# A change to a kernel

A Trainium2 kernel in raw Bass. Each change is traced through the code before it is run; then its result is given, and at the end why.

## The inputs

From the reference program:

~~~python
D_MODEL = 1024
BATCH = 1
SEQ = 1024
DEPTH = 1
N_META = 16
D_MIX = D_MODEL
LRU_WIDTH = D_MIX // 2
LRU_HEADS = 8
LRU_HEAD_DIM = LRU_WIDTH // LRU_HEADS
LRU_CONV = 4
LRU_C = 8.0
MLA_HEADS = 8
QK_NOPE = 64
QK_ROPE = 32
QK_DIM = QK_NOPE + QK_ROPE
V_DIM = (D_MIX - LRU_WIDTH) // MLA_HEADS
Q_LORA = 256
KV_LORA = 128
ROPE_THETA = 10000.0
Q_BLOCK = 128
D_FF = 2816
FFN_CONV = 3
EPS = 1e-6
NEG_INF = -1e30
IN_COLS = 2 * LRU_WIDTH + Q_LORA + KV_LORA + QK_ROPE
kernel_name = "hymba_rglru_mla_convglu_encoder"
_drawn_inputs = setup_inputs
def setup_inputs(seed: int = 0) -> dict:
    key = jax.random.key(seed)
    ks = jax.random.split(key, 32)
    f32 = jnp.float32
    def nrm(k, shape, fan_in):
        return jax.random.normal(k, shape, f32) * (fan_in ** -0.5)
    def gain(k, shape):
        return 1.0 + 0.02 * jax.random.normal(k, shape, f32)
    L = DEPTH
    a0 = jax.random.uniform(ks[10], (L, 2, LRU_WIDTH), f32, 0.9, 0.999)
    return {
        "x": jax.random.normal(ks[0], (BATCH, SEQ, D_MODEL), f32),
        "meta_tokens": jax.random.normal(ks[1], (N_META, D_MODEL), f32),
        "norm_mix_g": gain(ks[2], (L, D_MODEL)),
        "w_in": nrm(ks[3], (L, D_MODEL, IN_COLS), D_MODEL),
        "conv_lru_w": nrm(ks[4], (L, LRU_CONV, LRU_WIDTH), LRU_CONV),
        "conv_lru_b": 0.01 * jax.random.normal(ks[5], (L, LRU_WIDTH), f32),
        "lru_w_a": nrm(ks[6], (L, 2, LRU_HEADS, LRU_HEAD_DIM, LRU_HEAD_DIM), LRU_HEAD_DIM),
        "lru_b_a": 0.1 * jax.random.normal(ks[7], (L, 2, LRU_WIDTH), f32),
        "lru_w_x": nrm(ks[8], (L, 2, LRU_HEADS, LRU_HEAD_DIM, LRU_HEAD_DIM), LRU_HEAD_DIM),
        "lru_b_x": 0.1 * jax.random.normal(ks[9], (L, 2, LRU_WIDTH), f32),
        "lru_lambda": jnp.log(a0) - jnp.log1p(-a0),
        "lru_gate_g": gain(ks[11], (L, LRU_WIDTH)),
        "q_latent_g": gain(ks[12], (L, Q_LORA)),
        "w_uq": nrm(ks[13], (L, Q_LORA, MLA_HEADS * QK_DIM), Q_LORA),
        "kv_latent_g": gain(ks[14], (L, KV_LORA)),
        "w_ukv": nrm(ks[15], (L, KV_LORA, MLA_HEADS * (QK_NOPE + V_DIM)), KV_LORA),
        "q_norm_g": gain(ks[16], (L, QK_DIM)),
        "k_norm_g": gain(ks[17], (L, QK_DIM)),
        "mla_out_g": gain(ks[18], (L, MLA_HEADS * V_DIM)),
        "w_out": nrm(ks[19], (L, D_MIX, D_MODEL), D_MIX),
        "norm_ffn_g": gain(ks[20], (L, D_MODEL)),
        "w_ffn_up": nrm(ks[21], (L, D_MODEL, 2 * D_FF), D_MODEL),
        "conv_ffn_w": nrm(ks[22], (L, FFN_CONV, D_FF), FFN_CONV),
        "conv_ffn_b": 0.01 * jax.random.normal(ks[23], (L, D_FF), f32),
        "w_ffn_down": nrm(ks[24], (L, D_FF, D_MODEL), D_FF),
    }
def setup_inputs(seed=0):
    import zlib
    import numpy as np
    out = dict(_drawn_inputs(seed))
    spreads = {}
    factors = {'lru_b_a': 4.846,
     'lru_b_x': 3.138,
     'lru_gate_g': 5.191,
     'q_latent_g': 5.53,
     'kv_latent_g': 3.043,
     'q_norm_g': 5.045,
     'k_norm_g': 5.48,
     'mla_out_g': 5.512,
     'norm_ffn_g': 5.176,
     'conv_ffn_b': 8.0}
    for name, (base, spread) in spreads.items():
        noise = np.random.default_rng([zlib.crc32(name.encode()), seed]).standard_normal(out[name].shape)
        drawn = base * np.exp(spread * noise) if base else spread * noise
        out[name] = __import__('jax').numpy.asarray(drawn.astype(out[name].dtype))
    for name, factor in factors.items():
        out[name] = (out[name] * factor).astype(out[name].dtype)
    return out
~~~

## The kernel

This version passes the check below. Parts that the changes do not touch are left out, as marked.

~~~python
from contextlib import ExitStack
import numpy as np
import concourse.bass as bass
from concourse import mybir
F32 = mybir.dt.float32
F32R = mybir.dt.float32r
ACT = mybir.ActivationFunctionType
ALU = mybir.AluOpType
AX = mybir.AxisListType
P = 128
D = 1024
KD = D // P
# ... lines 13 to 15 left out
XT = SEQ // P
NT = XT + 1
# ... lines 18 to 21 left out
HEADS = 8
NOPE, ROPE = 64, 32
QK = NOPE + ROPE
VD = 64
# ... lines 26 to 33 left out
COLS = {}
# ... lines 35 to 69 left out
WORDS = 57048
VW = 2 * VD + 2
M_V = M_A
M_QK = M_V + NT * HEADS * VW
M_2 = M_QK + NT * 2 * HEADS * QK
def constants(place):
    c = {}
    at = M_SMALL
    for name, shape in [("ident", (P,)), ("par", (NCOL,)), ("sp2", (LF * 2,)), ("sp4n", (LF * 2,)), ("hb", (LF * 4,)),
                        ("ones", (P,)), ("gqk", (2, QK)), ("rope_c", (NT, ROPE)), ("rope_s", (NT, ROPE)),
                        ("lam_t", (6, LF * 2)), ("stat", (2, 64))]:
# ... lines 81 to 98 left out
NQ, NKV = HEADS * QK, HEADS * (NOPE + VD)
M_UQ = M_GW
M_UKV = M_UQ + 4 * NQ
assert M_WR + 6 * KD * P <= M_2 and M_UKV + 2 * NKV <= M_XC1 and M_KPE + T <= WORDS
def front_phase(nc, place, con, yl, qk, v, bank, dram, sem):
    par, ident, ones, stat = con["par"], con["ident"], con["ones"], con["stat"]
# ... lines 105 to 111 left out
    xc = [place(f"xc{b}", at, (T,)) for b, at in enumerate((M_XC0, M_XC1))]
    xc_h, xc_l = place("xc_h", M_XCS, (T,), F32R), place("xc_l", M_XCS + T, (T,), F32R)
    A, X, W = ([place(f"lru_{name}{d}", M_LRU + T * (3 * d + i), (T,)) for d in range(2)]
               for i, name in enumerate("axw"))
# ... lines 116 to 123 left out
    x_ss, x_r = stat[:, 0, 0:NT], stat[:, 0, 16:16 + NT]
    uq_h = place("uq_h", M_UQ, (2, NQ), F32R)
    uq_raw, uq_l = place("uq_raw", M_UQ + 2 * NQ, (2, NQ)), place("uq_l", M_UQ + 2 * NQ, (2, NQ), F32R)
# ... lines 127 to 129 left out
    qsq = place("q_sq", at, (HEADS, QK)); at += NQ
    ksq = place("k_sq", at, (HEADS, NOPE)); at += HEADS * NOPE
# ... lines 132 to 150 left out
        return LOAD_CH if (kind, f) in (("x", 0), ("c", 0)) else CH
# ... lines 152 to 157 left out
    def units_of(kind, f):
        if kind == "G":
            return [(kind, f, d, w, c) for d in range(2) for w in range(2) for c in range(3)]
        return [(kind, f, c) for c in range(1 if kind == "st" else len(chunks(kind, f)))]
    first_units = [(kind, 0, c) for c in range(len(LOAD_CH)) for kind in "xc"]
    later_units = [u for t in order for u in units_of(*t)]
    later_units.insert(later_units.index(("g", 1, 0)) + 1, ("st", 0, 0))
    units = first_units + later_units
    at_unit = {u: n for n, u in enumerate(units)}
    shared = later_units.index(("g", 0, 0))
    ST_BANK = (4 + shared) % 8
    rest = [u for u in later_units[shared:] if u[0] != "st"]
    bank_no = [n % 4 for n in range(len(first_units))] + [(4 + n) % 8 for n in range(shared)] +\
              [ST_BANK if u[0] == "st" else (ST_BANK + 1 + rest.index(u) % 7) % 8 for u in later_units[shared:]]
# ... lines 172 to 174 left out
    dve_reads = [u for u in units if u[0] in ("c", "st")]
    c_units = [u for u in units if u[0] == "c"]
    def ps(u):
        return bank(bank_no[at_unit[u]])
# ... lines 179 to 182 left out
    def wait_read(eng, u):
        if u in act_reads:
            eng.wait_ge(sem["read_act"], act_reads.index(u) + 1)
        else:
            eng.wait_ge(sem["read_dve"], dve_reads.index(u) + 1)
# ... lines 188 to 193 left out
    def tp(j):
        return bank(4 + 2 * (j % 2), 2).rearrange("p (k n) -> p k n", k=KD)
    def rows(i):
        return token_rows(i)[0]
# ... lines 198 to 200 left out
    st_ps = ps(("st", 0, 0))[:, 0:NT * ST].rearrange("p (i n) -> p i n", n=ST)
    PARTS = [(P, slice(0, XT)), (META, slice(XT, NT))]
    def q_ps(i):
        return bank(2 * (i % 2), 2).rearrange("p (b x) -> p b x", b=2)[:, :, 0:NQ // 2]
    def q_heads(i):
        return q_ps(i).rearrange("p b (h d) -> p b h d", d=QK)
    def kv_ps(i):
        return bank(4 + 2 * (i % 2), 2)
    def kv_heads(i):
        return kv_ps(i).rearrange("p (h d) -> p h d", d=NOPE + VD)
    def by_bank(ap):
        return ap.rearrange("p (b h) d -> p b h d", b=2)
    def sync(sp):
# ... lines 214 to 233 left out
        sp.dma_start(ident, dram["ident"]).then_inc(sem["ident_in"], 16)
        load_x(0)
        load_x(1)
        sp.dma_start(mix_g, dram["mix_g"].unsqueeze(0).broadcast_to([P, D])).then_inc(sem["mix_g_in"], 16)
# ... lines 238 to 265 left out
    def gpsimd(pool):
# ... lines 267 to 286 left out
        g = con["gqk"][:, :, NOPE:QK].unsqueeze(1).broadcast_to((P, NT, 2, ROPE))
        cs = con["rope_c"].unsqueeze(2).broadcast_to((P, NT, 2, ROPE))
        sn = con["rope_s"].unsqueeze(2).broadcast_to((P, NT, 2, ROPE))
        pool.wait_ge(sem["con_in"], 48)
        wait_tile(pool, ("st", 0))
# ... lines 292 to 313 left out
        for i in range(NT):
            n, b = rows(i), i % 2
            pool.wait_ge(sem["roped"], 3 * i + 3)
            nc.gpsimd.tensor_tensor(ra[b][0:n], ra[b][0:n], rp[b][0:n], ALU.add).then_inc(sem["rope_sum"], 1)
            pool.wait_ge(sem["head_rstd"], i + 1)
            rq, rk = (stat[0:n, b, 32 + 8 * w:40 + 8 * w].unsqueeze(2).broadcast_to((n, HEADS, ROPE)) for w in range(2))
            x = qk[0:n, i, :].rearrange("p (g h d) -> p g h d", g=2, d=QK)[:, :, :, NOPE:QK]
            nc.gpsimd.tensor_tensor(x[:, 1], kr[0:n, i].unsqueeze(1).broadcast_to((n, HEADS, ROPE)), rk, ALU.mult)
            pool.wait_ge(sem["rope_sum"], i + 1)
            nc.gpsimd.tensor_tensor(x[:, 0], ra[b][0:n], rq, ALU.mult).then_inc(sem["rope_done"], 1)
    def scalar(act):
        link = chain(act, sem["act_link"])
        def high_w(n):
            cols = ROPE if tiles[n][0] == "k" else P
            act.wait_ge(sem["w_in"][n % 3], 16 * (n // 3 + 1))
            nc.scalar.activation(w_h[n % 3][:, :, 0:cols], w_raw[n % 3][:, :, 0:cols], ACT.Copy).then_inc(sem["w_hi"], 1)
        def high_gw(f):
            act.wait_ge(sem["gw_in"], 16 * (f + 1))
            nc.scalar.activation(gw_h, gw_raw, ACT.Copy).then_inc(sem["gw_hi"], 1)
# ... lines 333 to 343 left out
        def high_x(j):
            n, t0 = LOADS[j]
            act.wait_ge(sem["x_t"], j + 1)
            nc.scalar.activation(xn_h[:, :, t0:t0 + n], tp(j)[:, :, 0:n], ACT.Copy).then_inc(sem["x_hi"], 1)
        def read_x(f, c):
# ... lines 349 to 354 left out
            nc.scalar.activation(xpad[:, 2 + c0:2 + c0 + cn], ps(("x", f, c))[:, 0:cn], ACT.Copy)\
              .then_inc(sem["read_act"], 1)
        def read_c(k, c):
# ... lines 358 to 362 left out
            nc.scalar.activation(c_h[:, k, c0:c0 + cn], x, ACT.Copy, scale=g).then_inc(sem["c_hi"], 1)
        def high_xc(f):
# ... lines 365 to 368 left out
            nc.scalar.activation(xc_h, xc[f % 2], ACT.Copy).then_inc(sem["xc_hi"], 1)
        def gates(f):
            for d in range(2):
                if f:
                    act.wait_ge(sem["scanned"], 2 * (f - 1) + d + 1)
                for w, out in ((0, A[d]), (1, X[d])):
                    hb = con["hb"][:, 4 * f + 2 * d + w:4 * f + 2 * d + w + 1]
                    for c, (c0, cn) in enumerate(CH):
                        wait_unit(act, ("G", f, d, w, c))
                        nc.scalar.activation(out[:, c0:c0 + cn], ps(("G", f, d, w, c))[:, 0:cn], ACT.Tanh,
                                             bias=hb, scale=0.5).then_inc(sem["read_act"], 1)
        def decay(f, between):
# ... lines 381 to 384 left out
            for d in range(2):
                nc.scalar.activation(W[d], A[d], ACT.Tanh, bias=p2[d], scale=p2[d]).then_inc(sem["w_tanh"], 1)
# ... lines 387 to 390 left out
            for d in range(2):
                nc.scalar.activation(A[d], A[d], ACT.Exp, bias=n4[d], scale=n4[d]).then_inc(sem["a_exp"], 1)
        def gelu(f):
            if f:
                act.wait_ge(sem["y_lru"], f)
            for c, (c0, cn) in enumerate(CH):
# ... lines 397 to 402 left out
        nc.scalar.activation(con["lam_t"][:, 1, :], con["lam_t"][:, 0, :], ACT.Exp, scale=-1.0).then_inc(sem["lam_e"], 1)
# ... lines 404 to 453 left out
        high_w(7)
        for c in range(3):
            read_x(3, c)
        for c in range(3):
            read_c(2, c)
        high_w(8)
        gates(2)
        high_xc(3)
        decay(2, lambda: high_gw(3))
        high_w(9)
        for c, (c0, cn) in enumerate(CH):
            wait_unit(act, ("k", 0, c))
            nc.scalar.activation(kpe_fm[:, c0:c0 + cn], ps(("k", 0, c))[0:ROPE, 0:cn], ACT.Copy)\
              .then_inc(sem["read_act"], 1)
        gelu(0)
        high_w(10)
        gates(3)
        decay(3, lambda: high_w(11))
        wait_tile(act, ("st", 0))
        for n, ts in PARTS:
            nc.scalar.activation(psq[0:n, ts], st_ps[0:n, ts, 16:16 + ROPE], ACT.Square).then_inc(sem["pe_sq"], 1)
        for n, ts in PARTS:
            nc.scalar.activation(kpe[0:n, ts], st_ps[0:n, ts, 16:16 + ROPE], ACT.Copy).then_inc(sem["kpe_tm"], 1)
        act.wait_ge(sem["uq_in"], 16)
        nc.scalar.activation(uq_h, uq_raw, ACT.Copy).then_inc(sem["uq_hi"], 1)
        act.wait_ge(sem["ukv_in"], 16)
        nc.scalar.activation(ukv_h, ukv_raw, ACT.Copy).then_inc(sem["ukv_hi"], 1)
        for f in range(1, LF):
            gelu(f)
        act.wait_ge(sem["kv_var"], 2)
        for n, ts in PARTS:
            nc.scalar.activation(r_kv[0:n, ts], r_kv[0:n, ts], ACT.Sqrt).then_inc(sem["kv_std"], 1)
        def head_std(i):
# ... lines 487 to 499 stand in the diff
            if i:
# ... lines 501 to 508 stand in the diff
            else:
                act.wait_ge(sem["k_summed"], i)
            nc.scalar.activation(ksq[0:n], kv_heads(i)[0:n, :, 0:NOPE], ACT.Square, scale=r_kv[0:n, i:i + 1])\
              .then_inc(sem["k_squares"], 1)
            vt = v[0:n, i, :].rearrange("p (h d) -> p h d", h=HEADS)
            nc.scalar.activation(vt[:, :, VD:2 * VD], kv_heads(i)[0:n, :, NOPE:], ACT.Copy, scale=r_kv[0:n, i:i + 1])\
              .then_inc(sem["v_hi"], 1)
            head_std(i)
    def vector(dve):
        link = chain(dve, sem["dve_link"])
        def low_w(n):
            cols = ROPE if tiles[n][0] == "k" else P
            dve.wait_ge(sem["w_hi"], n + 1)
            nc.vector.tensor_tensor(w_l[n % 3][:, :, 0:cols], w_raw[n % 3][:, :, 0:cols], f32(w_h[n % 3][:, :, 0:cols]),
                                    ALU.subtract).then_inc(sem["w_lo"], 1)
        def low_gw(f):
            dve.wait_ge(sem["gw_hi"], f + 1)
            nc.vector.tensor_tensor(gw_l, gw_raw, f32(gw_h), ALU.subtract).then_inc(sem["gw_lo"], 1)
        def var_x(j):
            n, _ = LOADS[j]
            dve.wait_ge(sem["x_sq"], j + 1)
            nc.vector.tensor_scalar(x_ss[0:n, j:j + 1], x_ss[0:n, j:j + 1], 1.0 / D, EPS, ALU.mult, ALU.add)\
              .then_inc(sem["x_var"], 1)
        def scale_x(j):
            n, _ = LOADS[j]
            dve.wait_ge(sem["x_std"], j + 1)
            link(nc.vector.reciprocal(x_r[0:n, j:j + 1], x_ss[0:n, j:j + 1]))
            if j == 0:
                dve.wait_ge(sem["mix_g_in"], 16)
            if j >= 2:
                dve.wait_ge(sem["x_t"], j - 1)
            nc.vector.scalar_tensor_tensor(out=xn[j % 2][0:n], in0=x_of(j), scalar=x_r[0:n, j:j + 1], in1=mix_g[0:n],
                                           op0=ALU.mult, op1=ALU.mult).then_inc(sem["xn"], 1)
# ... lines 542 to 553 left out
        def low_c(k, c):
            c0, cn = chunk(("c", k, c))
            g = col("q_g", k) if k < 2 else col("kv_g", 0)
            dve.wait_ge(sem["c_hi"], c_units.index(("c", k, c)) + 1)
# ... lines 558 to 665 left out
        for p, (n, ts) in enumerate(PARTS):
# ... lines 667 to 686 left out
        def rope_parts(i):
            n, b = rows(i), i % 2
# ... lines 689 to 691 left out
            x = q_heads(i)[0:n, :, :, NOPE:QK]
            c, s = (w[0:n, i, 0].unsqueeze(1).unsqueeze(1).broadcast_to((n, 2, HEADS // 2, ROPE)) for w in (cg, sg))
            p = by_bank(rp[b][0:n])
            nc.vector.tensor_tensor(by_bank(ra[b][0:n]), x, c, ALU.mult).then_inc(sem["roped"], 1)
            nc.vector.tensor_tensor(p[:, :, :, 0:half], x[:, :, :, half:], s[:, :, :, 0:half], ALU.mult)\
              .then_inc(sem["roped"], 1)
            nc.vector.tensor_tensor(p[:, :, :, half:], x[:, :, :, 0:half], s[:, :, :, half:], ALU.mult)\
              .then_inc(sem["roped"], 1)
        def sum_q(i):
            st = stat[0:rows(i), i % 2]
            dve.wait_ge(sem["q_squares"], i + 1)
            nc.vector.tensor_reduce(st[:, 16:24], qsq[0:rows(i)], AX.X, ALU.add).then_inc(sem["q_summed"], 1)
        def sum_k(i):
            st = stat[0:rows(i), i % 2]
            dve.wait_ge(sem["k_squares"], i + 1)
            nc.vector.tensor_reduce(st[:, 24:32], ksq[0:rows(i)], AX.X, ALU.add).then_inc(sem["k_summed"], 1)
        def head_var(i):
            n = rows(i)
            st = stat[0:n, i % 2]
            dve.wait_ge(sem["q_summed"], i + 1)
            nc.vector.tensor_scalar(st[:, 16:24], st[:, 16:24], 1.0 / QK, v_q[0:n, i:i + 1], ALU.mult, ALU.add)\
              .then_inc(sem["head_var"], 1)
            dve.wait_ge(sem["k_summed"], i + 1)
            nc.vector.tensor_scalar(st[:, 24:32], st[:, 24:32], v_pe[0:n, i:i + 1], 1.0 / QK, ALU.add, ALU.mult)\
              .then_inc(sem["head_var"], 1)
        def low_v(i):
            n = rows(i)
            dve.wait_ge(sem["v_hi"], i + 1)
            vt = v[0:n, i, :].rearrange("p (h d) -> p h d", h=HEADS)
            nc.vector.scalar_tensor_tensor(out=vt[:, :, 0:VD], in0=kv_heads(i)[0:n, :, NOPE:], scalar=r_kv[0:n, i:i + 1],
                                           in1=f32(vt[:, :, VD:2 * VD]), op0=ALU.mult, op1=ALU.subtract)
        def scale(i):
            n, b = rows(i), i % 2
            st = stat[0:n, b]
            dve.wait_ge(sem["head_std"], i + 1)
            if i >= 2:
# ... lines 728 to 737 stand in the diff
                                           op0=ALU.mult, op1=ALU.mult).then_inc(sem["kv_read"], 1)
        for i in range(NT):
            rope_parts(i)
            sum_q(i)
            sum_k(i)
            head_var(i)
            low_v(i)
            scale(i)
    def tensor(pe):
        def free_bank(u):
            n = at_unit[u]
            before = last_user(bank_no[n], n)
            if before:
                wait_read(pe, before)
            elif bank_no[n] >= 4:
                pe.wait_ge(sem["x_lo"], NL)
        def transpose_x(j):
            n, _ = LOADS[j]
            if j == 0:
                pe.wait_ge(sem["ident_in"], 16)
            pe.wait_ge(sem["xn"], j + 1)
            if j >= 2:
                pe.wait_ge(sem["x_lo"], j - 1)
            for k in range(KD):
                ins = nc.tensor.transpose(tp(j)[:, k, 0:n], xn[j % 2][0:n, P * k:P * k + P], ident[0:n, 0:n])
            ins.then_inc(sem["x_t"], 1)
        def project(u):
            kind, f, c = u
            n = tiles.index((kind, f))
            m = ROPE if kind == "k" else P
            c0, cn = chunk(u)
            if c == 0:
                pe.wait_ge(sem["w_lo"], n + 1)
            free_bank(u)
# ... lines 772 to 780 left out
        def gate_products(f):
            pe.wait_ge(sem["gw_lo"], f + 1)
            pe.wait_ge(sem["xc_lo"], f + 1)
            for u in units_of("G", f):
# ... lines 785 to 790 left out
                n = units_of("G", f).index(u)
                if ("G", f, n) in ST_AFTER:
                    statistics(ST_AFTER[("G", f, n)])
        def statistics(i):
            if i == 0:
# ... lines 796 to 798 left out
                free_bank(("st", 0, 0))
            st = st_ps[0:rows(i), i]
            for k in range(2):
                nc.tensor.matmul(st[:, 0:2], csq[:, k, tok(i)], ones[:, 0:2], start=k == 0, stop=k == 1)
            nc.tensor.matmul(st[:, 2:4], csq[:, 2, tok(i)], ones[:, 0:2], start=True, stop=True)
            ins = nc.tensor.transpose(st[:, 16:16 + ROPE], kpe_fm[:, tok(i)], ident[0:ROPE, 0:ROPE])
            if i == XT:
                ins.then_inc(sem["unit_done"], 1)
        def warm(n):
            if n == 0:
                pe.wait_ge(sem["ident_in"], 16)
            for _ in range((10, 0, 4, 5)[n]):
                nc.tensor.matmul(bank(3)[:, 0:P], ident, ident, start=True, stop=True)
# ... lines 812 to 821 left out
        for kind, f in order:
# ... lines 823 to 832 left out
        for i in range(NT):
            n = rows(i)
            if i < 2:
                free_banks(2 * i)
            else:
                pe.wait_ge(sem["q_scaled"], i - 1)
            for b in range(2):
                cols = slice(b * NQ // 2, (b + 1) * NQ // 2)
# ... lines 841 to 846 left out
            else:
                pe.wait_ge(sem["kv_read"], i - 1)
# ... lines 849 to 877 left out
def attention_out_phase(nc, place, con, qk, v, yl, ym, res_t, x_h, x_l, up_raw, s_h, s_l, halo, bank, dram, sem):
# ... lines 879 to 904 left out
    ident = con["ident"]
    def s_ps(g):
        return bank(2 * (g % 2), 2)
    o_ps = bank(4, 2)
    PREPARE = {0: ("tq0", "", "", "tq1"), 1: ("", "tk0", "", ""), 2: ("tk1", "", "a0", "a1"), 3: ("a2", "a3", "a4", "tm"),
               4: ("a5", "x0", "a6", "a7"), 5: ("a8", "x1", "a9", "a10"), 6: ("a11", "x2", "a12", "a13"),
               7: ("a14", "a15", "am", "r"), 8: ("", "", "", "")}
    FIRST = dict(PREPARE)
    FIRST.update({4: ("a5", "", "a6", "a7"), 5: ("a8", "", "a9", "a10"), 6: ("a11", "", "a12", "a13"), 8: ("x0", "x1", "x2", "")})
# ... lines 914 to 917 left out
    def side_jobs(h, s):
        places = [None] * 4
        for plan, head in [(FIRST if h < 0 else PREPARE, h + 1), (META_QUERIES, h), (LRU_SUMS, h)]:
            if 0 <= head < HEADS and not (plan is META_QUERIES and h != END) and not (plan is LRU_SUMS and h != END - 2):
                for i, kind in enumerate(plan.get(s, NONE)):
# ... lines 923 to 928 left out
    number = {j: n for n, j in enumerate(jobs)}
    first = len([j for s in range(SLOTS) for j in side_jobs(-1, s) if j])
    BY_ACT = {"r", "x0", "x1", "x2"}
    LOWS = [("tq0", 0), ("tq1", 0), ("tk0", 0), ("tk1", 0)]
    full = [place(f"qk_full{n}", WORDS - 8 - 512 * (n + 1), (512,), parts=QK) for n in range(len(LOWS))]
    assert M_Z <= WORDS - 8 - 512 * len(LOWS)
    def by_act(j):
        return j[0] in BY_ACT or j in LOWS
    HIGH = {"tq0": 1, "tq1": 1, "tk0": 1, "tk1": 1, "tm": 2, "xt": 1, "xo": 1}
    def side_of(j):
        n = number[j]
        if n >= first - 3 and n < first:
            return bank(4 + (n - first + 3) % 2, 1)
        return bank([6, 7, 2, 3, 0, 1][n % 6] if n < first else 6 + (n - first) % 2, 1)
    def before(j):
# ... lines 944 to 948 left out
        return jobs[n - 2:n - 1] if n > first + 1 else [("r", 0), ("am", 0)]
    def hi_upto(j):
        return sum(HIGH.get(i[0], 0) for i in jobs[:number[j]])
    def wait_read(eng, j):
        same = [i for i in jobs[:number[j] + 1] if by_act(i) == by_act(j)]
        eng.wait_ge(sem["side_read_act" if by_act(j) else "side_read_dve"], len(same))
    gain = {w: con["par"][0:QK, COLS["qk_g"] + i:COLS["qk_g"] + i + 1] for i, w in enumerate("qk")}
# ... lines 956 to 963 left out
    def rows(g):
        return P if g % SLOTS < XT else META
    G = HEADS * SLOTS
    def recip_row(eng, h):
# ... lines 968 to 974 left out
        eng.dma_start(rb, dram["recip"].unsqueeze(0).broadcast_to([VD, SEQ])).then_inc(sem["recip_in"], 16)
# ... lines 976 to 1008 left out
    ymeta_h, ymeta_l = (place(f"y_meta_{n}", con["late"] + 304 + 16 * b, (KD, 2), F32R) for b, n in enumerate("hl"))
    par, ones = con["par"], con["ones"]
    stat = con["stat"].rearrange("p a b -> p (a b)")
    r_y, ss2, r2 = [stat[:, NT * w:NT * w + NT] for w in range(2)], stat[:, 32:32 + NT], stat[:, 48:48 + NT]
# ... lines 1013 to 1027 left out
    def y_count(kind, j):
        n = ORDER.index((kind, j)) + 1
        return n + len([1 for k, _ in ORDER[:n] if k in "XT"])
    def upto(kind, t):
        return XT + 1 + GROUPS.index((kind, t)) + 1
# ... lines 1033 to 1048 left out
    side_x, side_y = side_of(("xt", END)), side_of(("xo", END))
# ... lines 1050 to 1066 left out
    def block_ps(n):
        return bank(4 + n % 4)
# ... lines 1069 to 1121 left out
    def gpsimd(pool):
# ... lines 1123 to 1129 left out
        for n, j in enumerate(LOWS):
# ... lines 1131 to 1133 left out
            settle(nc.gpsimd.tensor_tensor(lo[:, cs], full[n], f32(hi[0:QK, cs]), ALU.subtract))
# ... lines 1135 to 1140 left out
        for kind, j in ORDER:
            pieces = y_pieces(kind, j)
            for m, (y, high, low_part) in enumerate(pieces):
# ... lines 1144 to 1147 left out
        n = out_rows(i)
        act.wait_ge(sem["h_done"], upto("B", t))
        if t == XT:
            act.wait_ge(sem["wo_mm"], ALL)
        elif t >= 2:
            p = t // 2 - 1
            act.wait_ge(sem["hn_t"], NB * p + (5 if t % 2 else 2))
            act.wait_ge(sem["tok_sum"], 4 * p + 4)
        nc.scalar.activation(hn_of(t)[0:n], res(i)[0:n], ACT.Square, accum_out=ss2[0:n, t:t + 1]).then_inc(sem["h_sq"], 1)
    def std_h(act, t):
        n = out_rows(second[t])
        act.wait_ge(sem["h_var"], t + 1)
        nc.scalar.activation(ss2[0:n, t:t + 1], ss2[0:n, t:t + 1], ACT.Sqrt).then_inc(sem["h_std"], 1)
    def high_h(act, n):
        act.wait_ge(sem["hn_t"], n + 1)
        if n == 0:
            act.wait_ge(sem["wo_mm"], XT + 1)
        if n == 2 * NB:
            act.wait_ge(sem["y_lo"], Y_ALL)
            act.wait_ge(sem["wo_mm"], upto("M", XT))
        nc.scalar.activation(piece(x_h, n), block_ps(n), ACT.Copy).then_inc(sem["hn_hi"], 1)
    def scalar(act):
        def job(j):
            kind, h = j
            b = h % 2
            side = side_of(j)
            if kind in HIGH or kind in BY_ACT:
                act.wait_ge(sem["side_done"], number[j] + 1)
            if kind[:2] in ("tq", "tk"):
                c = int(kind[2])
                out = (q_h if kind[1] == "q" else k_h)[b]
                if j == ("tq0", 0):
                    act.wait_ge(sem["kv_mm"], NT)
                ins = nc.scalar.activation(out[0:QK, 512 * c:512 * c + 512], side[0:QK], ACT.Copy,
# ... lines 1182 to 1189 stand in the diff
                  .then_inc(sem["side_hi"], 1)
                ins = nc.scalar.activation(k_h[b][0:QK, SEQ:T], side[0:QK, META:2 * META], ACT.Copy, scale=gain["k"])
            elif kind == "xt":
                ins = nc.scalar.activation(x_e.rearrange("p t h c -> p (t h) c")[:, :, 0:2],
                                           side[:, 0:NT * NX].rearrange("p (n c) -> p n c", c=2), ACT.Copy)
            elif kind == "xo":
                ins = nc.scalar.activation(x_v[0:VD, 0, :], side[VD:P, 0:2 * NX], ACT.Copy)
            elif kind == "r":
                if h:
                    act.wait_ge(sem["row_in"], 16 * h)
                nc.scalar.activation(r_row, side[0:XT, 0:P], ACT.Copy, scale=-1.0).then_inc(sem["side_read_act"], 1)
                return
            elif kind[0] == "x":
                c = int(kind[1])
                w = 512 if c < 2 else META
                if c == 0:
                    if h:
                        act.wait_ge(sem["x_in"], 16 * h)
                    else:
                        act.wait_ge(sem["rope_done"], NT)
                nc.scalar.activation(x_one[:, 512 * c:512 * c + w], side[0:2, 0:w], ACT.Copy)\
                  .then_inc(sem["side_read_act"], 1)
                return
            else:
                return
            ins.then_inc(sem["side_hi"], 1)
        def split_y(kind, j):
            if j >= 2:
                act.wait_ge(sem["wo_mm"], j - 1 if kind == "L" else upto("B", j - 2))
            for y, high, _ in y_pieces(kind, j):
                nc.scalar.activation(high, y, ACT.Copy).then_inc(sem["y_hi"], 1)
        def split_w(m):
            k = m % KD
            if m < KD:
# ... lines 1224 to 1227 left out
            nc.scalar.activation(wo(m // KD, k)[0], raw_of(m), ACT.Copy, scale=g).then_inc(sem["wo_hi"], 1)
# ... lines 1229 to 1261 left out
        for h, s in steps:
            g = SLOTS * h + s
            if (h, s) == (-1, 3):
                nc.scalar.activation(warm, ident[0:1, 0:1], ACT.Exp)
            if h >= 1 and s == 2:
# ... lines 1267 to 1269 left out
                nc.scalar.activation(o_sb[0:VD + 2], o_ps[0:VD + 2], ACT.Copy).then_inc(sem["o_read"], 1)
                if h == HEADS - 1:
                    act.wait_ge(sem["x_max"], 1)
                    nc.scalar.activation(x_row, x_all, ACT.Exp, bias=x_v[QK:QK + NX, 3, 0:1], scale=SCALE)\
# ... lines 1274 to 1278 left out
            if 0 <= g < G:
                n = rows(g)
# ... lines 1281 to 1284 left out
                nc.scalar.activation(e_f[g % 3][0:n], s_ps(g)[0:n], ACT.Exp, scale=SCALE)
                if s == XT:
                    if h == 0:
                        act.wait_ge(sem["b_set"], 7 + len(LOWS))
                    nc.scalar.activation(e_m[0:n], s_ps(g)[0:n], ACT.Exp, scale=SCALE)
                    ins = nc.scalar.activation(e_m[64:64 + n], s_ps(g)[0:n], ACT.Exp, scale=SCALE)
                else:
                    ins = nc.scalar.activation(e_h[g % 3], s_ps(g), ACT.Exp, scale=SCALE)
# ... lines 1293 to 1314 left out
        for t in range(XT):
# ... lines 1316 to 1321 left out
            if t == 1:
                act.wait_ge(sem["up_in"][0], 16)
                nc.scalar.activation(s_h[0], up_raw[:, 0].rearrange("p (k n) -> p k n", k=4), ACT.Copy)\
# ... lines 1325 to 1327 left out
    def scalar_end(act):
        square_h(act, XT)
        for m, n in enumerate(blocks_in(NT)[1:]):
# ... lines 1331 to 1333 left out
    def vector(dve):
# ... lines 1335 to 1391 left out
        def job(j):
            kind, h = j
            b = h % 2
            side = side_of(j)
            if kind in HIGH:
                n_hi[0] += HIGH[kind]
                if j in LOWS:
# ... lines 1399 to 1402 left out
            if kind[:2] in ("tq", "tk"):
# ... lines 1404 to 1407 left out
                ins = low(lo[:, cs], side[0:QK], gain[kind[1]], hi[0:QK, cs])
            elif kind == "tm":
                low(q_l[b][:, SEQ:T], side[0:QK, 0:META], gain["q"], q_h[b][0:QK, SEQ:T])
                ins = low(k_l[b][:, SEQ:T], side[0:QK, META:2 * META], gain["k"], k_h[b][0:QK, SEQ:T])
            elif kind[0] == "a" and kind != "am":
                i = int(kind[1:])
                ins = nc.vector.tensor_reduce(mx3[:, i:i + 1], side, AX.X, ALU.max)
            elif kind == "am":
                s3 = side[:, 0:XT * META].rearrange("p (i n) -> p i n", n=META)
# ... lines 1417 to 1419 left out
            elif kind == "ys":
                ins = var_y(0, side)
            elif kind == "xt":
                xe = x_e.rearrange("p t h c -> p (t h) c")
                ins = nc.vector.tensor_tensor(xe[:, :, 2:4], side[:, 0:NT * NX].rearrange("p (n c) -> p n c", c=2),
                                              f32(xe[:, :, 0:2]), ALU.subtract)
            elif kind == "xo":
                link(nc.vector.tensor_tensor(x_v[0:VD, 1, :], side[0:VD, 0:2 * NX], x_v[0:VD, 0, :], ALU.add))
# ... lines 1428 to 1436 left out
        for h, s in steps:
# ... lines 1438 to 1440 left out
            n = rows(g - 1)
# ... lines 1442 to 1501 left out
        add(XT, bank(4), 0, XT, 0)
        def add_group(kind, t):
# ... lines 1504 to 1506 left out
            add(0, bank(GROUPS.index((kind, t)) % 4), w, second[t], c)
# ... lines 1508 to 1545 left out
            normalise(t)
            for u in {5: (6, 7, XT), 0: (), 6: (), 7: ()}.get(t, (t + 1,)):
                add_group("M", u)
            for n in blocks[0:2]:
                low_h(n)
            add_group("A", t + 1)
            if t == XT - 1:
                add_group("B", XT)
            if t % 2:
                token_sums(t // 2)
            if t == XT - 1:
                var_h(XT)
            for n in blocks[2:]:
                low_h(n)
            if t == 1:
                dve.wait_ge(sem["up_hi"], 1)
                nc.vector.tensor_tensor(s_l[0], up_raw[:, 0].rearrange("p (k n) -> p k n", k=4), f32(s_h[0]),
                                        ALU.subtract).then_inc(sem["up_lo"], 1)
        for m, n in enumerate(blocks_in(NT)):
            low_h(n)
            if m == 1:
                normalise(XT)
    def transpose_block(pe, n):
        p, b = divmod(n, NB)
        if BLOCKS[b][0] == "b":
            pe.wait_ge(sem["hn"], 2 * p + (1 if b < 2 else 2))
        else:
            pe.wait_ge(sem["tok_sum"], 4 * p + b - 2)
        if n >= 4:
            pe.wait_ge(sem["hn_lo"], n - 3)
        else:
            pe.wait_ge(sem["h_done"], XT + 1)
        x = hn_source(n)
        for k in range(4):
# ... lines 1580 to 1587 stand in the diff
            kind, h = j
            b = h % 2
            side = side_of(j)
            for i in before(j):
                wait_read(pe, i)
            if number[j] < 6 or j == ("tm", 0):
                done = {"tq0": 8, "tq1": 8, "tk0": 8, "tk1": 8}.get(kind, NT)
                pe.wait_ge(sem["q_scaled"], done)
                pe.wait_ge(sem["kv_read"], done)
                pe.wait_ge(sem["rope_done"], done)
            if kind[:2] in ("tq", "tk"):
                c0 = QK * (h + (HEADS if kind[1] == "k" else 0))
                for t in range(4):
                    ins = nc.tensor.transpose(side[0:QK, P * t:P * t + P], qk[:, 4 * int(kind[2]) + t, c0:c0 + QK], ident)
            elif kind == "tm":
                for w in range(2):
                    c0 = QK * (h + HEADS * w)
                    ins = nc.tensor.transpose(side[0:QK, META * w:META * w + META], qk[0:META, XT, c0:c0 + QK],
                                              ident[0:META, 0:META])
            elif kind == "am":
                pe.wait_ge(sem["side_hi"], hi_upto(j))
                for t in range(XT):
                    ins = nc.tensor.matmul(side[:, META * t:META * t + META], q_h[b][0:QK, tile_of(t)],
                                           k_h[b][0:QK, SEQ:T], start=True, stop=True)
            elif kind[0] == "a":
                pe.wait_ge(sem["side_hi"], hi_upto(j))
                c, t = divmod(int(kind[1:]), XT)
                ins = nc.tensor.matmul(side, q_h[b][0:QK, tile_of(t)], k_h[b][0:QK, 512 * c:512 * c + 512],
                                       start=True, stop=True)
            elif kind == "ys":
                pe.wait_ge(sem["ysum"], 3)
                ins = sums_y(0, side)
            elif kind == "r":
                wait_read(pe, ("am", h))
                ins = nc.tensor.transpose(side[0:XT, 0:P], mx_all, ident)
            elif kind in ("x0", "x1", "x2"):
                c = int(kind[1])
                w = 512 if c < 2 else META
                ks, qs = slice(512 * c, 512 * c + w), slice(T - 2, T)
                if c == 0:
                    wait_read(pe, ("tm", h))
                    if h == 0:
                        pe.wait_ge(sem["b_set"], 2 + len(LOWS))
                nc.tensor.matmul(side[0:2, 0:w], q_h[b][0:QK, qs], k_h[b][0:QK, ks], start=True, stop=False)
                nc.tensor.matmul(side[0:2, 0:w], q_l[b][:, qs], k_h[b][0:QK, ks], start=False, stop=False)
                ins = nc.tensor.matmul(side[0:2, 0:w], q_h[b][0:QK, qs], k_l[b][:, ks], start=False, stop=True)
            elif kind == "xt":
                pe.wait_ge(sem["x_prob"], 1)
                for t in range(NT):
                    n = rows(t)
                    ins = nc.tensor.transpose(side[0:n, NX * t:NX * t + NX], x_row[:, P * t:P * t + n],
                                              ident[0:NX, 0:NX])
            elif kind == "xo":
# ... lines 1641 to 1648 stand in the diff
                wait_read(pe, ("xt", HEADS - 1))
                pe.wait_ge(sem["h_done"], 2)
            for t in range(NT):
                n = rows(t)
                ins = nc.tensor.matmul(side[:, 4 * m:4 * m + 4], v[0:n, t, VW * m:VW * m + 2 * VD],
                                       x_e[0:n, t, m, :], start=t == 0, stop=t == XT)
            return ins
        def sums_y(w, ps):
            for j in range(NT):
                ins = nc.tensor.matmul(ps[0:out_rows(j), 2 * j:2 * j + 2], y_sum[:, sum_cols(w, j)], ones[:, 0:2],
                                       start=True, stop=True)
            return ins
        def lru_products(j, k):
            if k == 0:
                pe.wait_ge(sem["y_lo"], y_count("L", j))
                if j == 0:
                    wait_read(pe, ("r", END))
                elif j == 2:
                    wait_read(pe, ("xt", END))
                elif j == 5:
                    wait_read(pe, ("xo", END))
                else:
                    pe.wait_ge(sem["h_done"], {1: 1, 3: 3, 4: 4, 6: 5, 7: 6}[j])
            if j == 0:
                pe.wait_ge(sem["wo_lo"], k + 1)
            yh, y_lo = split_of("L", j)
            ins = split_products(nc, lru_bank(j), yh[:, k, :], y_lo[:, k, :], *wo(0, k), k == 0, k == LF - 1)
            if k == LF - 1:
                ins.then_inc(sem["wo_mm"], 1)
        def place_job(h, s, js, i):
            if js[i]:
                job(js[i])
            elif h == END and s in (6, 7):
                meta_pv(4 * (s - 6) + i)
            if h == END and s in L_SLOT:
                lru_products(L_SLOT[s], i)
        def scores(g, c):
            h, s = divmod(g, SLOTS)
            b = h % 2
            ks = slice(P * s, P * s + rows(g))
# ... lines 1689 to 1694 left out
            out = s_ps(g)[0:rows(g), cs]
# ... lines 1696 to 1700 left out
        def pv(g, c):
            h, s = divmod(g, SLOTS)
            n = rows(g)
# ... lines 1704 to 1738 left out
        for k in range(LF):
            ins = split_products(nc, bank(4)[0:2], ymeta_h[:, k, :], ymeta_l[:, k, :], *wo(0, k), k == 0, k == LF - 1)
        ins.then_inc(sem["wo_mm"], 1)
        for q, (kind, t) in enumerate(GROUPS):
# ... lines 1743 to 1750 left out
            for k in range(LF):
                if t == 0:
                    pe.wait_ge(sem["wo_lo"], KD * c + LF * w + k + 1)
                ins = split_products(nc, bank(q % 4)[0:n], yh[:, LF * w + k, 0:n], y_lo[:, LF * w + k, 0:n],
# ... lines 1755 to 1769 left out
def ffn_phase(nc, place, con, hn_m, wo_all, h, x_h, x_l, up_raw, s_h, s_l, halo, bank, dram, out, sem):
# ... lines 1771 to 1783 left out
    a_slots = [[place(f"a_{n}{b}", base + 3 * D + HALF_D * (2 * b + m), (HALF_D,), F32R) for m, n in enumerate("hl")]
               for b in range(2)]
    b_slots = [[place(f"dn_{n}{b}", base + (5 * D, 7 * D)[b] + HALF_D * m, (HALF_D,), F32R) for m, n in enumerate("hl")]
# ... lines 1787 to 1789 left out
    for x, n, i in ((a_slots, "a", 0), (b_slots, "dn", 2)):
        x.append([place(f"{n}_{m}2", M_H + D * (i + j), (HALF_D,), F32R) for j, m in enumerate("hl")])
    staged = [place(f"staged{b}", M_H + 2 * D * (2 + b), (4, HALF_D)) for b in range(2)]
    b11, t1, t2, b21 = (BLOCKS.index(n) for n in ("b11", "t1", "t2", "b21"))
# ... lines 1794 to 1797 left out
    summed = {q: dram["down_sums"][n] for n, q in enumerate(("11", "21", "22"))}
# ... lines 1799 to 1828 left out
    def acc(j, a):
        b = PRODUCTS[j][2]
        return bank(a if b == 0 else b)
# ... lines 1832 to 1870 left out
    def last_split(kind, n):
        return down_splits(LAST - 1, 6) + LAST_SPLITS.index((kind, n)) + 1
    def last_bank(n):
        return bank((0, 3, 2, 1, 4, 5, 6, 7)[n % 8])
# ... lines 1875 to 1890 left out
    def sync(sp):
# ... lines 1892 to 1931 left out
        for n, (q, i) in enumerate(LAST_TILES):
# ... lines 1933 to 1967 left out
    def scalar_first(act):
        act.wait_ge(sem["up_sum"], SUM_S1)
        nc.scalar.activation(s_h[1], first_sums["s1"], ACT.Copy).then_inc(sem["up_hi"], 1)
        nc.scalar.activation(s_h[3], raw[A12], ACT.Copy).then_inc(sem["up_hi"], 1)
    def scalar(act):
        def col(name, i):
            return par[:, bass.ds(COLS[name] + i, 1)]
        def high(slot, x):
            nc.scalar.activation(s_h[slot], x, ACT.Copy).then_inc(sem["up_hi"], 1)
# ... lines 1977 to 2005 left out
        def read(g, a, n, j, q):
            ready(act, "pr_mm", products(g, a, n))
            nc.scalar.activation(target(g, a, q), acc(j, a), ACT.Copy).then_inc(sem["acc_act"], 1)
        def high_a(g, k):
# ... lines 2010 to 2019 left out
            nc.scalar.activation(a_slots[SLOT[k]][0], a_of(k), ACT.Copy).then_inc(sem["dn_hi"], 1)
        def high_b(g, k):
# ... lines 2022 to 2025 left out
            nc.scalar.activation(b_slots[SLOT[k]][0], b_of(k), ACT.Copy).then_inc(sem["dn_hi"], 1)
# ... lines 2027 to 2029 left out
        def stage(g, k, p):
# ... lines 2031 to 2036 left out
            nc.scalar.activation(staged[b][:, 2 * p:2 * p + 2, :], bank(4 + 2 * p, 2).rearrange("p (i n) -> p i n", i=2),
                                 ACT.Copy).then_inc(sem["dn_act"], 1)
        def tap(g, m):
            ready(act, "acc_dve", dve_reads(g, 0, E12))
            if m == 0:
                ready(act, "prod", 4 * g)
                act.wait_ge(sem["halo_mm"], g + 1)
                for e in range(2):
                    nc.scalar.activation(gs[e][:, 1:2], bank(1)[:, 2 * e:2 * e + 1], ACT.Copy).then_inc(sem["halo_in"], 1)
# ... lines 2046 to 2048 left out
            nc.scalar.activation(cv[m], gs[m][:, 1:1 + SEQ], ACT.Identity, scale=col("ffn_w", 6 * g + 3 * m),
# ... lines 2050 to 2117 left out
        def last_high_b(e):
            act.wait_ge(sem["dn_in"][e], 16 * LAST + 16)
            act.wait_ge(sem["pr_mm"], products(LAST, 1, P6))
            nc.scalar.activation(last_b[0][:, 2 * e:2 * e + 2], b_raw[e].rearrange("p (c n) -> p c n", c=2), ACT.Copy)\
              .then_inc(sem["dn_hi"], 1)
        def last_high_a(n):
            act.wait_ge(sem["pr_mm"], products(LAST, 1, P2))
            act.wait_ge(sem["prod"], 4 * LAST + n + 1)
            nc.scalar.activation(last_a[0][:, n], part(av, A_ORDER[n]), ACT.Copy).then_inc(sem["dn_hi"], 1)
        high_s2(0, 0)
        act.wait_ge(sem["halo_t"], 1)
        nc.scalar.activation(halo, bank(1)[:, 0:2 * KD].rearrange("p (k n) -> p k n", n=2)[:, :, 1], ACT.Copy)\
# ... lines 2130 to 2143 left out
    def vector(dve):
# ... lines 2145 to 2268 left out
        def add_down(g, k):
            for i in range(4):
# ... lines 2271 to 2274 left out
                nc.vector.tensor_tensor(r, bank(4 + i), r, ALU.add).then_inc(sem["dn_read"], 1)
# ... lines 2276 to 2359 left out
        def last_add(n):
            q, i = LAST_TILES[n]
            r = last_sum[q][:, i]
            if i == 0:
                if q == "12":
                    dve.wait_ge(sem["dn_read"], down_added(LAST - 1, 6))
                else:
                    dve.wait_ge(sem["stored"], 16 * (4 + ("21", "11", "22").index(q)))
# ... lines 2368 to 2405 left out
    def unit_product(pe, g, a, j):
# ... lines 2407 to 2410 left out
        b = BLOCKS.index(name)
        for k in range(4):
            xs = [x[:, :, b, P * k:P * k + P] for x in (x_h, x_l)]
            terms = ((s_h, 0), (s_h, 1), (s_l, 0))
            for n, (s, w) in enumerate(terms):
# ... lines 2416 to 2422 left out
    def tensor(pe):
        def halo_product(g):
            pe.wait_ge(sem["halo_sum"], 8 * g + 8)
            ready(pe, "prod", 4 * g)
            for m in range(2):
                ins = nc.tensor.matmul(bank(1)[:, 2 * m:2 * m + 2], hacc[:, m, :], ones[:, 0:2], start=True, stop=True)
# ... lines 2429 to 2436 left out
        def first_unit():
# ... lines 2438 to 2441 left out
            for k in range(KD):
                ins = nc.tensor.transpose(bank(1)[:, 2 * k:2 * k + 2], hn_m[0:2, P * k:P * k + P], con["ident"][0:2, 0:2])
# ... lines 2444 to 2449 left out
        def last_product(n):
# ... lines 2451 to 2464 left out
            for e in range(2):
                a = A_ORDER.index({(0, 0): "11", (1, 1): "22", (0, 1): "12", (1, 0): "21"}[e, int(t)])
# ... lines 2467 to 2470 left out
        def down(g, k):
            pe.wait_ge(sem["dn_lo"], down_splits(g, k))
            (a_h, a_l), (w_h, w_l) = a_slots[SLOT[k]], b_slots[SLOT[k]]
            for i in range(4):
# ... lines 2475 to 2480 left out
                for n, (x, w) in enumerate(terms):
                    ins = nc.tensor.matmul(bank(4 + i), x[:, ts], w, start=k in FRESH and n == 0, stop=n == 2,
# ... lines 2483 to 2500 left out
k_squares q_summed k_summed head_var head_std head_rstd roped rope_sum rope_done q_scaled v_hi kv_read v_ones b_set sums_in sums_recip recip_row recip_in y_mul e_hi e_lo side_done side_hi
side_read_act side_read_dve s_done pv_done o_read x_y x_exp dve_link3 x_max x_in row_in
# ... lines 2503 to 2505 left out
def build(nc, dram, out):
    with ExitStack() as ctx:
        place = Place(nc)
        con = constants(place)
        sem = {n: ctx.enter_context(nc.semaphore(n)) for n in SEMS}
# ... lines 2511 to 2517 left out
        all_banks = ctx.enter_context(nc.psum_tensor("banks", [P, 8 * 512], F32))
        def bank(b, n=1):
            return all_banks[:, 512 * b:512 * (b + n)]
        yl = place("y_lru", M_YL, (LF, T))
        qk = place("qk", M_QK, (NT, 2 * HEADS * QK))
        v = place("v", M_V, (NT, HEADS * VW), F32R)
        front = front_phase(nc, place, con, yl, qk, v, bank, dram, sem)
# ... lines 2525 to 2528 left out
        attention = attention_out_phase(nc, place, con, qk, v, yl, ym, h, x_h, x_l, up_raw, s_h, s_l, halo, bank, dram, sem)
        ffn = ffn_phase(nc, place, con, attention["hn_meta"], attention["groups"], h, x_h, x_l, up_raw, s_h, s_l, halo, bank, dram, out, sem)
# ... lines 2531 to 2560 left out
def _pack(inputs):
# ... lines 2562 to 2568 left out
    head_g[:, 0:NOPE] = np.stack([a["q_norm_g"][0], a["k_norm_g"][0]])[:, 0:NOPE]
    head_g[:, NOPE:QK] = 1.0
# ... lines 2571 to 2578 left out
    for d in range(2):
        for w, name in enumerate(["lru_w_a", "lru_w_x"]):
# ... lines 2581 to 2596 left out
    gqk = np.broadcast_to(np.stack([a["q_norm_g"][0], a["k_norm_g"][0]])[None], (P, 2, QK))
    up = a["w_ffn_up"][0].reshape(2, KD // 2, P, 2, NFF // 2, 2, P).transpose(4, 3, 5, 0, 2, 1, 6)
    up = up.reshape(NFF, 4, P, KD // 2 * P)
    return {
# ... lines 2601 to 2604 left out
        "ident": np.eye(P, dtype=np.float32), "gqk": np.ascontiguousarray(gqk), "rope_c": rc, "rope_s": rs,
        "w_uq": a["w_uq"][0], "w_ukv": a["w_ukv"][0], "w_out": a["w_out"][0],
        "ffn_g": np.ascontiguousarray(np.broadcast_to(a["norm_ffn_g"][0][None], (P, D))),
# ... lines 2608 to 2623 left out
~~~

## The check

Each version is built for the chip and then run in the instruction-level simulator with its race detector on. The run must end, and the outputs must be finite and agree with the reference within bounds. A version can fail by a data race, a semaphore race, a deadlock, NaN or inf, wrong values, a read of memory that it has not written, or a refusal by the build. The simulator fills memory that was never written with NaN and refuses most reads of bytes that still belong to an earlier tile.

## Change 1, to the kernel above

~~~diff
--- before.py
+++ after.py
@@ -487,13 +487,6 @@
             st = stat[0:rows(i), i % 2]
             act.wait_ge(sem["head_var"], 2 * i + 2)
             nc.scalar.activation(st[:, 16:32], st[:, 16:32], ACT.Sqrt).then_inc(sem["head_std"], 1)
-        def scale_q(i):
-            n = rows(i)
-            act.wait_ge(sem["head_rstd"], i + 1)
-            for h in range(HEADS):
-                ins = nc.scalar.activation(qk[0:n, i, QK * h:QK * h + NOPE], q_heads(i)[0:n, h // 4, h % 4, 0:NOPE], ACT.Copy,
-                                           scale=stat[0:n, i % 2, 32 + h:33 + h])
-            ins.then_inc(sem["q_scaled"], 1)
         for i in range(NT):
             n = rows(i)
             act.wait_ge(sem["q_mm"], i + 1)
@@ -501,8 +494,6 @@
                 act.wait_ge(sem["q_summed"], i)
             nc.scalar.activation(qsq[0:n].rearrange("p (b h) d -> p b (h d)", b=2), q_ps(i)[0:n], ACT.Square)\
               .then_inc(sem["q_squares"], 1)
-            if i:
-                scale_q(i - 1)
             act.wait_ge(sem["kv_mm"], i + 1)
             if i == 0:
                 act.wait_ge(sem["kv_rstd"], 2)
@@ -728,10 +719,9 @@
                 dve.wait_ge(sem["rope_done"], i - 1)
             nc.vector.reciprocal(st[:, 32:48], st[:, 16:32]).then_inc(sem["head_rstd"], 1)
             dve.wait_ge(sem["head_rstd"], i + 1)
-            if i == XT:
-                x = qk[0:n, i, 0:NQ].rearrange("p (b h d) -> p b h d", b=2, d=QK)[:, :, :, 0:NOPE]
-                rq = st[:, 32:40].rearrange("p (b h) -> p b h", b=2).unsqueeze(3).broadcast_to((n, 2, HEADS // 2, NOPE))
-                nc.vector.tensor_tensor(x, q_heads(i)[0:n, :, :, 0:NOPE], rq, ALU.mult).then_inc(sem["q_scaled"], 1)
+            x = qk[0:n, i, 0:NQ].rearrange("p (b h d) -> p b h d", b=2, d=QK)[:, :, :, 0:NOPE]
+            rq = st[:, 32:40].rearrange("p (b h) -> p b h", b=2).unsqueeze(3).broadcast_to((n, 2, HEADS // 2, NOPE))
+            nc.vector.tensor_tensor(x, q_heads(i)[0:n, :, :, 0:NOPE], rq, ALU.mult).then_inc(sem["q_scaled"], 1)
             x = qk[0:n, i, NQ:].rearrange("p (h d) -> p h d", d=QK)[:, :, 0:NOPE]
             rk = st[:, 40:48].unsqueeze(2).broadcast_to((n, HEADS, NOPE))
             nc.vector.scalar_tensor_tensor(out=x, in0=kv_heads(i)[0:n, :, 0:NOPE], scalar=r_kv[0:n, i:i + 1], in1=rk,
@@ -1182,8 +1172,10 @@
                                            scale=gain[kind[1]])
                 if j in LOWS:
                     ins.then_inc(sem["side_hi"], 1)
-                    nc.scalar.activation(full[LOWS.index(j)], side[0:QK], ACT.Copy, scale=gain[kind[1]])\
-                      .then_inc(sem["side_read_act"], 1)
+                    if j == LOWS[-1]:
+                        for n, i in enumerate(LOWS):
+                            nc.scalar.activation(full[n], side_of(i)[0:QK], ACT.Copy, scale=gain[i[0][1]])\
+                              .then_inc(sem["side_read_act"], 1)
                     return
             elif kind == "tm":
                 nc.scalar.activation(q_h[b][0:QK, SEQ:T], side[0:QK, 0:META], ACT.Copy, scale=gain["q"])\
@@ -1580,8 +1572,8 @@
             ins = nc.tensor.transpose(block_ps(n)[:, P * k:P * k + P], x[:, P * k:P * k + P], ident)
         ins.then_inc(sem["hn_t"], 1)
     def tensor(pe):
-        WARM = {"am": 6}
-        WARM.update({f"a{n}": 1 for n in range(5, 2 * XT)})
+        WARM = {"tk0": 10, "am": 8}
+        WARM.update({f"a{n}": 1 for n in range(2 * XT)})
         def tile_of(i):
             return slice(P * i, P * i + P) if i < XT else slice(SEQ, T)
         def job(j):
@@ -1641,8 +1633,10 @@
                 ins = meta_pv(HEADS - 1)
             ins.then_inc(sem["side_done"], 1)
             if h == 0 and kind in WARM:
+                if kind == "a0":
+                    pe.wait_ge(sem["kv_read"], NT)
                 for _ in range(WARM[kind]):
-                    nc.tensor.matmul(bank(5)[:, 0:P], ident, ident, start=True, stop=True)
+                    nc.tensor.matmul(bank(3 if kind == "tk0" else 5)[:, 0:P], ident, ident, start=True, stop=True)
         def meta_pv(m):
             side = side_of(("xo", HEADS - 1))
             if m == 0:
~~~

### Trace

1. Hunks in order.
   - `scale_q` is deleted from ACT: its `head_rstd` wait, reads of `q_ps` and `stat` 32:40, writes of `qk`, and the `q_scaled` increment.
   - Its call `if i: scale_q(i - 1)` is deleted.
   - The DVE form in `scale(i)`, formerly for `i == XT` only, now runs for every i. It touches `q_ps(i)`, `st[:, 32:40]`, `qk` and `q_scaled`.
   - ACT `job(j)`: the four `full[n]` copies move into the job of `LOWS[-1]`, with four `side_read_act` increments.
   - `WARM`: `tk0` gets 10, `am` goes from 6 to 8, and a0..a4 are added to a5..a15.
   - The warm block waits `kv_read >= NT` at a0 and uses bank 3 for `tk0`, else bank 5.

2. Count of `q_scaled`. Before: ACT tiles 0..7 plus DVE tile 8, which is 9. After: DVE tiles 0..8, which is 9. PE waits `q_scaled, i - 1` for i >= 2. At i=2 it waits 1 (tile 0, banks 0,1), at i=5 it waits 4 (tile 3, banks 2,3), at i=8 it waits 7 (tile 6, banks 0,1). Each value names the tile that last held the bank pair. All increments now come from one engine, so a count identifies its tile.

3. Does `q_scaled` from DVE cover every reader of `q_ps(i)`? The readers are the ACT Square, three DVE reads in `rope_parts(i)`, and the new read. `sum_q(i)` waits `q_squares, i + 1` before `scale(i)`, so the Square is finished. The rope reads come earlier on DVE, whose queue the Trainium skill calls strict FIFO. `sum_q(i)`'s result is also awaited through `q_summed`. Moreover, `head_std >= i+1` stands on `head_var`, awaited by ACT, and those DVE instructions follow the rope reads. The PE overwrite is ordered.

4. Does the read of `rq` see landed reciprocals? The reciprocal increments `head_rstd`, then `dve.wait_ge(sem["head_rstd"], i + 1)` stands before the tensor_tensor. This wait orders the same-engine read here, and it is present. Closed for all i.

5. Is the new operand set legal at n=128? Input 0 is PSUM with free shape (2,4,64): bank step 512, head step 96, element step 1. Input 1 is an SBUF broadcast of 2x4 values. The output is SBUF fp32 with steps 384, 96, 1. There is one PSUM tensor input only, within the skill's PSUM page rule. All start at partition 0. The same form existed for n=16; only the partition count grows to 128.

6. Writes to `qk`: DVE writes columns 96h..96h+63, Pool writes 96h+64..96h+95. The bytes are disjoint. Head 0: 0..63 against 64..95; head 7: 672..735 against 736..767. No overlap.

7. What did the removed ACT wait on `head_rstd` protect? Later ACT writes are `qsq`, `ksq`, `v` and `st[:, 16:32]`. `qsq` has `q_summed, i`; `ksq` has `k_summed, i`. The Sqrt on st waits `head_var, 2 * i + 2`, which DVE issues after the reciprocal of tile i-2, the previous reader of that parity. After the loop, ACT has seen `head_var` 18, produced by DVE after `scale(7)`; this is later than `head_rstd` 8, the last removed wait. Nothing is lost there. The rewrite of `st[:, 32:48]` waits `rope_done, i - 1`, which covers Pool's read two tiles back; ACT no longer reads it.

8. Could the move make a cycle? PE q(2) needs `scale(0)` on DVE, which needs `head_std` 1 from ACT. That needs `kv_mm` 1 and `head_var` 2, from PE kv(0) and DVE `head_var(0)`. PE issues kv(0) before q(2), and no step of tile 0 waits for tile 2. At i=8, PE needs `scale(6)`, which by the same argument needs nothing later than tile 6. ACT now waits less. No cycle.

9. PSUM collisions in the front loop. DVE in `scale(i)` reads pair 2*(i%2). ACT at that time may square tile i+1, in the other pair. Example: i=3 has banks 2,3 and tile 4 has banks 0,1. ACT squaring tile i+2 needs `q_mm`, hence PE q(i+2), hence `q_scaled` i+1. Ordered.

10. Job numbers: tq0=0, tq1=1, tk0=2, tk1=3, a0=4, a1=5, a2=6, a3=7, a4=8, tm=9. Banks from `[6, 7, 2, 3, 0, 1][n % 6]`: 6, 7, 2, 3, 0, 1, 6, 7, 2, 3. At the delayed copies the four tiles must still be in banks 6, 7, 2, 3. a0 and a1 use banks 0 and 1. a2, a3, a4 and tm are the first to overwrite. Their release goes through `before(j)`, whose body is partly left out. `wait_read` counts `side_read_act` as 1, 2, 3, 4 for tq0..tk1, and the new loop increments in LOWS order. Value 1 thus still means that bank 6 has been copied and value 4 that bank 3 has.

11. Can delaying the increments deadlock? ACT at tk1 waits `side_done >= 4`, which needs PE to finish tk1. PE would block only if something up to tk1 waited for `side_read_act`. Jobs 0..3 are each the first in their bank, so reuse gives no cause; the deciding lines of `before` for n < 6 are left out. a0 waits `side_hi >= 4`, and those increments remain beside each high copy, with the fourth issued before the delayed loop. Pool's subtraction loop follows LOWS order; its wait lines are left out.

12. Operands of the copies: `i[0][1]` gives q, q, k, k. `side_of(i)[0:QK]` is (96,512) and `full[n]` is (96,512). The names `n` and `i` are local and `return` follows. ACT has waited `side_done` 4, so all four tiles are landed. `full` is written later than before, never earlier.

13. Warm matmuls on bank 3 after tk0. The last front user is q tile 7 (pair 2,3). tk0 waited `q_scaled >= 8`, which by step 3 covers every read of tile 7, now including ACT's Square through DVE. Tile 8 is in banks 0,1. tk1 transposes into bank 3 afterwards on PE; four 128-column transposes rewrite all 512 columns of partitions 0..95. Is bank 3 read by ACT meanwhile? tk0's copy reads bank 2, and the delayed copy of bank 3 waits for `side_done` 4, signalled after the warm products. PE matmuls complete in order, as the Trainium skill states.

14. Warm matmuls on bank 5 from a0. The last front user is kv tile 8, banks 4,5. a0 has number 4 < 6, so `done` is NT and `kv_read >= 9` was already awaited; the new wait repeats it. `kv_read` 9 follows `low_v(8)` and the awaited ACT reads. The next user of bank 5 is x1, at number first-2, with first-3..first-1 on banks 4, 5, 4. It comes after a15 and am on PE. Its own `start=True` resets the bits. `am` with 8 adds only repeats.

15. PE's early jobs: `q_scaled >= 8` for tq0..tk1 covers tiles 0..7, now with DVE `qk` writes. `kv_read` 8 and `rope_done` 8 cover the rest. tm waits all three at 9. No unwritten `qk` column is read.

16. Weighing: no fault follows from the printed lines. The riskiest new access is the late ACT read of banks 6, 7, 2 after tk1. It closes on the `side_read_act` counts incremented after each copy, with the partly hidden `before` the remaining doubt. The second is bank 3, closed by `pe.wait_ge(sem["q_scaled"], done)`. The forecast is a pass.

Verdict before the run: it passes the check (chance of passing: 88 in 100).

### Result

The version passed the check. It also gave the right result on a Trainium2 chip.

## Why change 1 passed

A near version failed with a data race:

~~~text
PsumBankConflict: PSUM bank conflict (core 0): PE WRITE(banks) and the earlier Activation READ(banks) both use PSUM bank 5, partitions 0-31, and nothing orders them: the earlier instruction is Activation instruction #212 and engine PE is only synchronized with Activation instructions through #209.
Prior Instruction I-1399 : ACT Activation out=[dt.float32r@v_62_set+8384:[[9360, 16], [130, 8], [1, 64]]] in=[dt.float32@banks_set+2112:[[4096, 16], [128, 8], [1, 64]], 0, dt.float32@lam_t_58_set+24:[[48, 16], [1, 1]], 0] func=ActivationFunctionType.Copy  update:S[v_hi]++1
[cut]
~~~

From that version to this one:

~~~diff
--- before.py
+++ after.py
@@ -1573,5 +1573,5 @@
         ins.then_inc(sem["hn_t"], 1)
     def tensor(pe):
-        WARM = {"tk1": 16, "am": 8}
+        WARM = {"tk0": 10, "am": 8}
         WARM.update({f"a{n}": 1 for n in range(2 * XT)})
         def tile_of(i):
@@ -1634,6 +1634,8 @@
             ins.then_inc(sem["side_done"], 1)
             if h == 0 and kind in WARM:
+                if kind == "a0":
+                    pe.wait_ge(sem["kv_read"], NT)
                 for _ in range(WARM[kind]):
-                    nc.tensor.matmul(bank(5)[:, 0:P], ident, ident, start=True, stop=True)
+                    nc.tensor.matmul(bank(3 if kind == "tk0" else 5)[:, 0:P], ident, ident, start=True, stop=True)
         def meta_pv(m):
             side = side_of(("xo", HEADS - 1))
~~~

The easiest place to break is the extended warm-up on PE, which writes scratch products into PSUM banks. In the near version `WARM = {"tk1": 16, "am": 8}` wrote to `bank(5)`. `tk1` waits only `done = 8` on `kv_read`, while kv tile 8 (16 rows) still occupies banks 4 and 5. The message names that pair: a PE write in bank 5 against the ACT read that makes `v_hi` for tile 8, offset 2112 = 4·512 + 64. PE was synchronized through #209, and the read is #212.

This version warms after `tk0` in bank 3. Its last front-phase user is q tile 7 (banks 2 and 3), covered by `pe.wait_ge(sem["q_scaled"], done)` with 8. Bank 5 is first warmed after `a0`. There `kv_read >= NT` holds: `low_v(8)` waits `v_hi` 9 before the DVE instruction that makes `kv_read` 9. By the printed job order `a0` is number 4, so its own wait already asks for NT, and the added wait repeats it. Moving the early warm-up off bank 5 is what cures the race.

The rule, from the message and the Trainium skill's PSUM page: two engines' accesses to one bank and quadrant must be ordered, whatever the columns. The kernel before the change warmed bank 5 only from `a5` on, behind those NT waits.

The trace in hindsight. The forecast was right. Step 14 decided it: bank 5 is free only at `kv_read` 9, which follows the ACT reads, and `a0` already awaits 9. Step 13 gave the matching reason for bank 3. Steps 10 and 11 rested on the left-out body of `before(j)` and Pool's left-out waits. The pass settles those doubts for the simulator, and the correct chip run agrees with it. Step 3 leaned in part on DVE queue order for the rope reads of `q_ps`, and the race detector reported nothing there.

To carry over. When dummy matmuls are added or moved earlier, find for each bank they write the last front-phase tile placed there, and check that the semaphore count already awaited covers that tile's ACT and DVE reads, not just the tile before it.
